# A change to a kernel

A Trainium2 kernel in raw Bass. Each change is traced through the code before it is run; then its result is given, and at the end why.

## The inputs

From the reference program:

~~~python
D_MODEL = 1024
BATCH = 1
SEQ = 256
DEPTH = 2
GRID_W = 64
CTX_LEN = 256
LN_EPS = 1e-5
D_CONV = 512
CONV_WIDTH = 31
N_Q_HEADS = 8
N_KV_HEADS = 2
HEAD_DIM = 64
WINDOW = 128
BLOCK = 128
ROPE_BASE = 10000.0
D_ATTN = N_Q_HEADS * HEAD_DIM
D_KV = N_KV_HEADS * HEAD_DIM
N_MLSTM_HEADS = 4
MLSTM_HEAD_DIM = 128
D_MLSTM = N_MLSTM_HEADS * MLSTM_HEAD_DIM
CHUNK = 64
N_GATE_COLS = 2 * 2 * N_MLSTM_HEADS
N_BRANCHES = 3
IN_SPLITS = (2 * D_CONV, D_ATTN, D_KV, D_KV, D_MLSTM, D_MLSTM, D_MLSTM, D_MLSTM, N_GATE_COLS, N_BRANCHES * D_MODEL)
D_IN = 2 * D_CONV + D_ATTN + 2 * D_KV + 4 * D_MLSTM + N_GATE_COLS + N_BRANCHES * D_MODEL
N_EXPERTS = 16
N_GROUPS = 4
EXPERTS_PER_GROUP = N_EXPERTS // N_GROUPS
TOP_K = 2
D_EXPERT = 512
kernel_name = "hybrid_conv_swa_mlstm_moe_dit"
_drawn_inputs = setup_inputs
def setup_inputs(seed: int = 0) -> dict:
    key = jax.random.key(seed)
    ks = iter(jax.random.split(key, 40))
    f32 = jnp.float32
    def nrm(shape, scale):
        return jax.random.normal(next(ks), shape, f32) * scale
    D = D_MODEL
    beta = (8.0 * DEPTH) ** -0.25
    f_bias = jnp.linspace(3.0, 6.0, N_MLSTM_HEADS, dtype=f32)
    ig_b = nrm((DEPTH, 2, N_MLSTM_HEADS), 0.1)
    fg_b = f_bias + nrm((DEPTH, 2, N_MLSTM_HEADS), 0.1)
    return {
        "x": nrm((BATCH, SEQ, D), 1.0),
        "c": nrm((BATCH, D), 1.0),
        "ctx": nrm((BATCH, CTX_LEN, D), 1.0),
        "c_ctx": nrm((D,), 1.0),
        "ln_in_g": 1.0 + nrm((D,), 0.02),
        "ln_in_b": nrm((D,), 0.02),
        "w_router": nrm((D, N_EXPERTS), D ** -0.5),
        "b_router": nrm((N_EXPERTS,), 0.01),
        "w_mod": nrm((DEPTH, D, 6 * D), D ** -0.5),
        "b_mod": nrm((DEPTH, 6 * D), 0.02),
        "w_in": nrm((DEPTH, D, D_IN), D ** -0.5),
        "conv_w": nrm((DEPTH, CONV_WIDTH, D_CONV), CONV_WIDTH ** -0.5),
        "conv_b": nrm((DEPTH, D_CONV), 0.02),
        "conv_ln_g": 1.0 + nrm((DEPTH, D_CONV), 0.02),
        "conv_ln_b": nrm((DEPTH, D_CONV), 0.02),
        "w_a_out": nrm((DEPTH, D_CONV, D), D_CONV ** -0.5),
        "attn_sink": nrm((DEPTH, N_Q_HEADS), 0.5),
        "w_b_out": nrm((DEPTH, D_ATTN, D), D_ATTN ** -0.5),
        "mlstm_gate_b": jnp.stack([ig_b, fg_b], axis=2),
        "mlstm_norm_g": 1.0 + nrm((DEPTH, D_MLSTM), 0.02),
        "w_c_out": nrm((DEPTH, D_MLSTM, D), D_MLSTM ** -0.5),
        "w_out": nrm((DEPTH, D, D), beta * D ** -0.5),
        "ln1_g": 1.0 + nrm((DEPTH, D), 0.02),
        "ln1_b": nrm((DEPTH, D), 0.02),
        "moe_w_gu": nrm((DEPTH, N_EXPERTS, D, 2 * D_EXPERT), D ** -0.5),
        "moe_w_dn": nrm((DEPTH, N_EXPERTS, D_EXPERT, D), beta * D_EXPERT ** -0.5),
        "ln2_g": 1.0 + nrm((DEPTH, D), 0.02),
        "ln2_b": nrm((DEPTH, D), 0.02),
    }
def setup_inputs(seed=0):
    import zlib
    import numpy as np
    out = dict(_drawn_inputs(seed))
    spreads = {}
    factors = {'conv_b': 6.042,
     'conv_ln_g': 7.382,
     'conv_ln_b': 8.0,
     'attn_sink': 22.82,
     'mlstm_norm_g': 7.351}
    for name, (base, spread) in spreads.items():
        noise = np.random.default_rng([zlib.crc32(name.encode()), seed]).standard_normal(out[name].shape)
        drawn = base * np.exp(spread * noise) if base else spread * noise
        out[name] = __import__('jax').numpy.asarray(drawn.astype(out[name].dtype))
    for name, factor in factors.items():
        out[name] = (out[name] * factor).astype(out[name].dtype)
    return out
~~~

## The kernel

This version passes the check below. Parts that the changes do not touch are left out, as marked.

~~~python
from contextlib import ExitStack
import numpy as np
import concourse.bass as bass
from concourse import mybir
F32 = mybir.dt.float32
ALU = mybir.AluOpType
ACT = mybir.ActivationFunctionType
AX_X = mybir.AxisListType.X
P = 128
D = 1024
KD = D // P
DEPTH = 2
S_LAT, S_CTX = 256, 256
T = S_LAT + S_CTX
TT = T // P
D_CONV, TAPS = 512, 31
PAD = TAPS // 2
CT = D_CONV // P
NQ, NKV, DH = 8, 2, 64
NH, MH = 4, 128
WINDOW, GRID_W, ROPE_BASE = 128, 64, 10000.0
NE, NG, EPG, DE, TOP_K = 16, 4, 4, 512, 2
FT = DE // P
EPS = 1e-5
ALPHA = (2.0 * DEPTH) ** 0.25
A_SCALE = DH ** -0.5
K_SCALE = MH ** -0.5
NEG = -1e30
NS = 6
SLOT = KD * 256
BANKS = 8
ROTATED = 7
MOD_BANK = 7
CAP = P // 4
QUAD = P // CAP
NX = KD + FT
MAX_BLOCKS = 48
NO_ROW = float(16 * T)
FIRST_GAIN = 4
C_A, C_Q, C_K, C_V = 0, 1024, 1536, 1664
C_MQ, C_MK, C_MV, C_MO, C_MG, C_BG = 1792, 2304, 2816, 3328, 3840, 3856
SH1, SC1, G1, SH2, SC2, G2 = 0, 8, 16, 24, 32, 40
N_MOD = 6 * KD
UNITS = [(h, d) for h in range(NH) for d in range(2)]
def token_tiles(layer):
    return TT if layer < DEPTH - 1 else S_LAT // P
def attention_groups(layer):
    return [(qt, g) for qt in range(token_tiles(layer)) for g in range(NKV)]
def attention_pairs(layer):
    return [(qt, g, p) for qt, g in attention_groups(layer) for p in range(2)]
def attention_steps(layer):
    return len(attention_pairs(layer)) + 3
def key_range(qt):
    return (0, T) if qt < S_LAT // P else (S_LAT, T)
MOD_GROUPS = [
# ... lines 56 to 60 left out
MOD_HALVES = [[(m, u, half) for m, u in group for half in range(2)] for group in MOD_GROUPS]
MOD_ORDER = [x for halves in MOD_HALVES for x in halves]
MOD_AT = 2 * max(len(group) for group in MOD_GROUPS) - 2
TOKENS_STEP, PREP_STEP, CONTEXT_STEP = 1, 2, 4
def mod_group(m, u):
    return next(g for g, group in enumerate(MOD_GROUPS) if (m, u) in group)
def halves_to(g):
    return sum(len(halves) for halves in MOD_HALVES[:g + 1])
def gate_groups(layer):
    return (1,) if layer == 0 else (2, 3)
MOD_SPOTS = ([("mqk", t) for t in range(8)] + [("mv", c, h) for c in range(2) for h in range(2)]
             + [("mo", h) for h in range(2)] + [("step", i) for i in (0, 1)] + [("step", i) for i in range(4, 17)]
             + [("unit", i) for i in range(5)])
MOD_SPREAD = dict(zip(MOD_SPOTS, MOD_HALVES[1] + MOD_HALVES[2]))
COLUMNS_STEP, COLUMNS_UNIT = 5, len(UNITS)
def mod_at(layer, *spot):
    return MOD_SPREAD.get(spot) if layer == 0 else None
def scan_ranges(s, d, n):
    lat, ctx = (0, 2 * P), None
    if s == 0:
        full = [(P, 2 * P)] if d == 0 else []
    elif s == 1:
        full = [] if d == 0 else [(0, P)]
    elif s == 2:
        full = [lat, (3 * P, 4 * P)] if d == 0 else [lat]
    else:
        full = [lat] if d == 0 else [lat, (2 * P, 3 * P)]
    return [r for r in full if r[1] <= n]
def scan_tiles(t, d):
    return [s for s in range(TT) if s == t or any(a <= t * P < b for a, b in scan_ranges(s, d, T))]
def joined(ranges):
    out = []
    for a, b in sorted(ranges):
        if out and out[-1][1] == a:
            out[-1] = (out[-1][0], b)
        else:
            out.append((a, b))
    return out
def blocks(layer):
    tokens = token_tiles(layer) * P
    return (TOP_K * tokens - NE) // CAP + NE
def block_quads(layer):
    return (blocks(layer) + QUAD - 1) // QUAD
NORM_TILES = [TT] + [token_tiles(l) for l in range(DEPTH) for which in range(2)]
def norm_halves(w):
    return sum(NORM_TILES[:w]) // 2
def on_scalar(which, h, k, tiles):
    if which:
        return k % 2 == 1 or (tiles > 2 and h == 0)
    return h == 0
# ... lines 111 to 191 left out
def route_constants():
    p = np.arange(P)[:, None]
    blocks_from = np.broadcast_to(CAP * np.arange(MAX_BLOCKS + 1)[None, :], (P, MAX_BLOCKS + 1))
    places = np.broadcast_to(np.arange(S_LAT)[None, :], (P, S_LAT))
    token = p + P * np.arange(TT)[None, :]
    block_row = np.broadcast_to(np.concatenate([np.arange(MAX_BLOCKS), CAP * np.arange(1, QUAD * TT)])[None, :],
                                (P, MAX_BLOCKS + QUAD * TT - 1))
    rows = [np.stack([token + 1, 2 * token + c + 1, 0 * token], 2).reshape(P, 3 * TT) for c in range(2)]
    return np.concatenate([blocks_from, places, *rows, p // CAP - QUAD, block_row], 1).astype(np.float32)
# ... lines 201 to 232 left out
def build(nc, a, out):
    order, place = psum_order()
    with ExitStack() as ctx:
        def sb(name, shape):
            return ctx.enter_context(nc.sbuf_tensor(name, shape, F32))
        H = sb("H", [P, TT, D])
        uT = sb("uT", [P, KD, T])
# ... lines 240 to 252 left out
        ident = sb("ident", [P, P])
        perm = sb("perm", [P, P])
        before = sb("before", [P, P])
# ... lines 256 to 264 left out
        cwT = sb("cwT", [P, DEPTH, CT, TAPS])
# ... lines 266 to 303 left out
        x_row = ctx.enter_context(nc.sbuf_tensor("x_row", [P, MAX_BLOCKS // QUAD], mybir.dt.uint32))
        y_row = ctx.enter_context(nc.sbuf_tensor("y_row", [P, MAX_BLOCKS], mybir.dt.uint32))
        expert_id = ctx.enter_context(nc.sbuf_tensor("expert_id", [1, MAX_BLOCKS], mybir.dt.int32))
        blocks_to = ctx.enter_context(nc.sbuf_tensor("blocks_to", [1, NE], mybir.dt.int32))
        n_blocks = [blocks(l) for l in range(DEPTH)]
        n_quads = [block_quads(l) for l in range(DEPTH)]
        us = nc.dram_tensor("us", [T, D], F32).ap()
        ys = nc.dram_tensor("ys", [T * TOP_K * QUAD, D // QUAD], F32).ap()
# ... lines 312 to 369 left out
        def ln_rows_of(w):
            return (ln_g, ln_b) if w % 2 == 0 else g_rows
# ... lines 372 to 386 left out
        psum = [ctx.enter_context(nc.psum_tensor(f"psum{b}", [P, 512], F32)) for b in range(BANKS)]
        def sem(name):
            return ctx.enter_context(nc.semaphore(name))
        ready = [sem(f"psum_ready{b}") for b in range(ROTATED)]
        drained = [sem(f"psum_drained{b}") for b in range(ROTATED)]
# ... lines 392 to 404 left out
        ln_var, ln_std = sem("ln_var"), sem("ln_std")
# ... lines 406 to 417 left out
        G_BANK, D_BANK, H_BANK, X_BANK = (0, 1), (2, 3), (4, 5), (6, 7)
        quads_ready = [sem(f"quad_transposes_ready{i}") for i in range(2)]
        quads_drained = [sem(f"quad_transposes_drained{i}") for i in range(2)]
# ... lines 421 to 437 left out
        def bank(*key):
            return psum[place[key][0]]
        def wait_ready(eng, *key):
            eng.wait_ge(ready[place[key][0]], place[key][1] + 1)
        def wait_bank(pe, *key):
            if place[key][1] > 0:
                pe.wait_ge(drained[place[key][0]], place[key][1])
        def wait_drained(eng, *key):
            eng.wait_ge(drained[place[key][0]], place[key][1] + 1)
        def ready_of(*key):
            return ready[place[key][0]]
        def drained_of(*key):
            return drained[place[key][0]]
        blk_base = [sum(n_blocks[:l]) for l in range(DEPTH)]
        quad_base = [sum(n_quads[:l]) for l in range(DEPTH)]
        def up_bank(l, b):
            return psum[G_BANK[b % 2]][:, 0:2 * P]
        def down_bank(l, b):
            return psum[D_BANK[0 if l else b % 2]][:, 0:2 * P]
        def hidden_bank(l, b):
            return psum[D_BANK[1] if l else H_BANK[b % 2]][:, 0:P]
        def quad_bank(l, p, i):
            return psum[D_BANK[1]] if l and p else psum[X_BANK[i]]
        def token_bank(t, q):
            return psum[QUAD + q][:, t * 2 * P:(t + 1) * 2 * P]
        def quads_before(l, u):
            return sum((n - 1 + u) // 2 for n in n_quads[:l])
        def stores_before(l, u):
            return sum((n + 1 - u) // 2 for n in n_blocks[:l])
# ... lines 467 to 471 left out
        def slot8(s):
            return ring[:, s, :].rearrange("p (k n) -> p k n", k=KD)
        def slot4(s):
            return ring[:, s, :].rearrange("p (k n) -> p k n", k=FT)
        def slot_wide(s):
            return ring[:, s, :].rearrange("p (k n) -> p k n", k=4)
# ... lines 478 to 480 left out
            def used(key, last):
                stream.append((key, ready_of(*last), place[last][1] + 1))
            def used_modulation(x):
                if x:
                    stream.append((("mod",) + x, mod_used, MOD_ORDER.index(x) + 1))
# ... lines 486 to 523 left out
        def slot_of(*key):
            return index[key] % NS
        def wait_slot(eng, *key):
            n = index[key]
            layers_before = sum(index[("expert", l, 0)] < n for l in range(DEPTH))
            eng.wait_ge(loaded[n % NS], 32 * (n // NS + 1 - layers_before))
# ... lines 530 to 563 left out
        SETUP, SMALL, FIRST_SMALL = 16 * len(setup), 16 * len(small), 16 * len(first_small)
        @block.sync
        def _(sp):
# ... lines 567 to 600 left out
            def load_when_free(key):
                n = index[key]
                if key == ("a", 1, 0):
                    for t in range(2):
                        sp.wait_ge(gathered[t], 16)
                if n >= NS:
                    sp.wait_ge(stream[n - NS][1], stream[n - NS][2])
                load(key)
            def expert_parts(l):
                gu = a["moe_w_gu"][l].rearrange("e (p k) n -> k e p n", k=KD)
                dn = a["moe_w_dn"][l].rearrange("e (x p) n -> x e p n", x=FT)
                return [gu[x] for x in range(KD)] + [dn[x] for x in range(FT)]
            def stage_first_parts(l):
                wait_ready(sp, "yb", l, KD - 1)
                parts = expert_parts(l)
                for x in range(4):
                    sp.dma_start(staging[x], parts[x][1]).then_inc(w_staged[x], 16)
            def load_expert(l):
# ... lines 619 to 625 left out
                for e in range(1, NE):
                    for x in range(4 if e == 1 else 0, NX):
# ... lines 628 to 631 left out
                        elif x == 8:
                            sp.wait_ge(quads_ready[1], quad_base[l] + 1)
                            for t in range(nt):
                                sp.wait_ge(us_stored[t], 16 * (l + 1))
# ... lines 636 to 660 left out
        def _(pool):
            def load_norm_rows(w):
                pool.wait_ge(rows_used, w)
                for x, dst in zip("gb", ln_rows_of(w)):
                    pool.dma_start(dst, a[f"ln{2 - w % 2}_{x}"][(w - 1) // 2].partition_broadcast(P))\
                        .then_inc(ln_loaded, 16)
            def dispatch_and_collect(l):
# ... lines 668 to 675 left out
                def gather_quad(p):
                    if p >= 3:
                        pool.wait_ge(quads_ready[1], quad_base[l] + p - 1)
                    pool.indirect_dma_start(x_blk[:, p % 2, :], None, us, bass.IndirectOffsetOnAxis(x_row[:, p:p + 1], 0),
                                            bounds_check=T - 1, oob_is_err=False)\
                        .then_inc(quad_loaded[p % 2], 16)
# ... lines 682 to 688 left out
                def block_to_token(b):
                    if b >= 2:
                        pool.wait_ge(block_added, QUAD * (b - 1))
                    nc.gpsimd.tensor_scalar(to_token[:, b % 2, :], latent_row, x_row_f[:, b:b + 1], w_slot[:, b:b + 1],
                                            ALU.is_equal, ALU.mult).then_inc(to_token_ready, 1)
                def hidden(b):
                    u = b % 2
                    pool.wait_ge(silu_ready, base + b + 1)
                    if b >= 2:
                        pool.wait_ge(hidT_ready, base + b - 1)
                    nc.gpsimd.tensor_tensor(hid_blk[:, u, :], gated_blk[:, u, :], silu_blk[:, u, :], ALU.mult)\
                        .then_inc(up_drained, 1)
# ... lines 701 to 729 left out
                pool.dma_start(dst, src).then_inc(setup_loaded, 16)
            for l in range(DEPTH):
                if l:
                    wait_ready(pool, "ig", l - 1)
                else:
                    pool.wait_ge(wgate_cleared, 1)
                pool.dma_start(wgate[:, :, 0:16], win[l][:, :, C_MG:C_MG + 16]).then_inc(wgate_loaded, 16)
                pool.wait_ge(hn_ready, l + 1)
                pool.dma_start(route_row, a["k_route"]).then_inc(route_row_loaded, 16)
                wait_drained(pool, "out", l, 3, token_tiles(l) // 2 - 1)
                load_norm_rows(2 * l + 1)
                dispatch_and_collect(l)
            pool.wait_ge(ln_loaded, 32 * (1 + 2 * DEPTH))
            for h in range(2):
                pool.wait_ge(x_loaded[h], 16)
            pool.wait_ge(wgate_loaded, 16 * DEPTH)
            pool.wait_ge(setup_loaded, SETUP)
        u_base = lambda l, which: 4 * (2 * l + which)
        pairs_done = [0, len(attention_pairs(0))]
        groups_done = [0, len(attention_groups(0))]
        @block.tensor
        def _(pe):
            def mm(dst, lhsT, rhs, start=True, stop=True):
                return nc.tensor.matmul(dst, lhsT, rhs, start=start, stop=stop)
            def done(ins, *key):
                ins.then_inc(ready_of(*key), 1)
            pe.wait_ge(c_rows_loaded, FIRST_SMALL)
            done(nc.tensor.transpose(bank("c")[:, 0:16], c_rows, ident[0:16, 0:16]), "c")
            def small_rows_to_columns():
                pe.wait_ge(rows_loaded, SMALL)
                wait_bank(pe, "prep")
                prep = bank("prep")
                n_small = N_MOD + 12
                for l in range(DEPTH):
                    nc.tensor.transpose(prep[:, l * n_small:(l + 1) * n_small], small_rows[:, l, :],
                                        ident[0:n_small, 0:n_small])
                for l in range(DEPTH):
                    for j in range(CT):
                        o = 136 + (l * CT + j) * TAPS
                        nc.tensor.transpose(prep[:, o:o + TAPS], cw_rows[:, l, j * P:(j + 1) * P], ident[0:TAPS, 0:TAPS])
                done(nc.tensor.transpose(prep[:, 384:384 + 32 * DEPTH], norm_rows, ident[0:32 * DEPTH, 0:32 * DEPTH]),
                     "prep")
            for l in range(DEPTH):
                nt = token_tiles(l)
                n = nt * P
                def modulation(x):
                    if x is None:
                        return
                    m, u, half = x
                    g = mod_group(m, u)
                    s = MOD_GROUPS[g].index((m, u))
                    wait_slot(pe, "mod", *x)
                    if g and (s, half) == (0, 0):
                        pe.wait_ge(mod_kept, g)
                    w = slot_wide(slot_of("mod", *x))
                    for q in range(4):
                        last = mm(psum[MOD_BANK][32 * q:32 * q + 32, :],
                                  cT[:, 4 * half + q, MOD_AT - 2 * s:MOD_AT - 2 * s + 32], w[:, q, :],
                                  (s, half) == (0, 0), (s, half) == (len(MOD_GROUPS[g]) - 1, 1))
                    last.then_inc(mod_used, 1)
                def modulation_columns(g):
                    pe.wait_ge(mod_kept, g + 1)
                    wait_bank(pe, "modt", g)
                    c = 2 * len(MOD_GROUPS[g])
                    for j in range(4):
                        last = mm(bank("modt", g)[:, j * c:(j + 1) * c], mod_rows[:, j * P:(j + 1) * P], select[:, 0:c])
                    done(last, "modt", g)
                def transposes(which, h, first=0, last_k=KD // 2):
                    pe.wait_ge(h_ready, 2 * (norm_halves(2 * l + which) + h + 1))
                    for k in range(first, last_k):
                        key = ("tr2" if which else "tr1", l, h, k)
                        wait_bank(pe, *key)
                        for i in range(4):
                            t, c = 2 * h + i % 2, 2 * k + i // 2
                            last = nc.tensor.transpose(bank(*key)[:, i * P:(i + 1) * P], H[:, t, c * P:(c + 1) * P],
                                                       ident[:, :])
                        done(last, *key)
                if l == 0:
                    pe.wait_ge(c_ready, 1)
                    for s, x in enumerate(MOD_HALVES[0]):
                        if s == PREP_STEP:
                            small_rows_to_columns()
                        if s == TOKENS_STEP:
                            transposes(0, 0)
                        if s == CONTEXT_STEP:
                            transposes(0, 1, 0, 2)
                        modulation(x)
                    modulation_columns(0)
                    transposes(0, 1, 2)
                else:
                    transposes(0, 0)
                def inputs_ready(h):
                    for k in range(KD // 2):
                        wait_drained(pe, "tr1", l, h, k)
                def by_channel(w, cols, width, *key):
                    wait_bank(pe, *key)
                    for k in range(KD):
                        if key == ("val", l, 0) and k % 2 == 0:
                            for h in range(width // 256):
                                wait_drained(pe, "tr1", l, h, k // 2)
                        last = mm(bank(*key)[:, 0:width], w[:, k, cols:cols + P], uT[:, k, 0:width], k == 0, k == KD - 1)
                    done(last, *key)
                for j in range(CT):
                    wait_slot(pe, "a", l, j)
                    w = slot8(slot_of("a", l, j))
                    by_channel(w, 0, n, "val", l, j)
                    by_channel(w, P, n, "gate", l, j)
                    if l and j == 0:
                        transposes(0, 1)
                if l:
                    inputs_ready(1)
                wait_slot(pe, "v", l)
                w = slot8(slot_of("v", l))
                wait_bank(pe, "v", l)
                for t in range(TT):
                    for k in range(KD):
                        last = mm(bank("v", l)[:, t * P:(t + 1) * P], uT[:, k, t * P:(t + 1) * P], w[:, k, 0:P],
                                  k == 0, k == KD - 1)
                done(last, "v", l)
                pe.wait_ge(setup_loaded, SETUP)
                pe.wait_ge(wgate_loaded, 16 * (l + 1))
                wait_bank(pe, "ig", l)
                for k in range(KD):
                    q = 32 * (k % 4)
                    last = mm(bank("ig", l)[q:q + 32, :], wgate[:, k, :], uT[:, k, :], k < 4, k >= 4)
                done(last, "ig", l)
                wait_slot(pe, "kk", l)
                by_channel(slot8(slot_of("kk", l)), 0, T, "qk", l, 4)
                wait_drained(pe, "ig", l)
                wait_bank(pe, "igs", l)
                done(mm(bank("igs", l)[:, :], gate_select[:, :], gate_sums), "igs", l)
                for c in range(2):
                    wait_slot(pe, "q", l, c)
                    for g in range(2):
                        by_channel(slot8(slot_of("q", l, c)), g * P, n, "qk", l, 2 * c + g)
                for t in range(5):
                    wait_drained(pe, "qk", l, t)
                    wait_bank(pe, "perm", l, t)
                    done(mm(bank("perm", l, t)[:, 0:S_LAT], perm[:, :], qkT[:, t, 0:S_LAT]), "perm", l, t)
                for c in range(4):
                    wait_slot(pe, "mqk", l, c)
# ... lines 871 to 873 left out
                def by_token(kind, c, tiles):
                    wait_slot(pe, kind, l, c)
                    w = slot8(slot_of(kind, l, c))
                    for h in range(tiles // 2):
                        wait_bank(pe, kind, l, c, h)
                        for t in (2 * h, 2 * h + 1):
                            for k in range(KD):
                                last = mm(bank(kind, l, c, h)[:, (t % 2) * 256:(t % 2 + 1) * 256],
                                          uT[:, k, t * P:(t + 1) * P], w[:, k, :], k == 0, k == KD - 1)
                        done(last, kind, l, c, h)
                        if kind == "mv":
# ... lines 885 to 887 left out
                def conv_norm(key, src):
                    wait_bank(pe, key, l)
                    for j in range(CT):
                        last = mm(bank(key, l)[:, 0:n], ones_mean[:, :], src[:, j, 0:n], j == 0, j == CT - 1)
                    done(last, key, l)
                by_token("mv", 0, TT)
# ... lines 894 to 901 left out
                def scores(i):
                    qt, g, p = pairs[i]
                    k0, k1 = key_range(qt)
                    for u in range(2):
                        wait_bank(pe, "S", l, i, u)
                    for u in range(2):
                        r = slice(DH * u, DH * u + DH)
                        done(mm(bank("S", l, i, u)[:, k0:k1], qkT[r, 2 * g + p, qt * P:(qt + 1) * P],
                                qkT[r, 4 + g, k0:k1]), "S", l, i, u)
                def outputs_of_group(x):
# ... lines 912 to 919 left out
                    for p in range(2):
                        for u in range(2):
                            mm(b[u * DH:(u + 1) * DH, (2 + p) * P:(3 + p) * P],
                               a_rden[:, x % 2, 2 * p + u:2 * p + u + 1].broadcast_to([P, DH]), ident[:, :])
                    for kt in range(k0 // P, k1 // P):
                        for u in range(2):
                            last = mm(b[u * DH:(u + 1) * DH, 0:2 * P], v_tok[:, kt, g * DH:(g + 1) * DH],
                                      pT_buf[x % 2][:, kt, u * 2 * P:(u + 1) * 2 * P], kt == k0 // P, kt == k1 // P - 1)
                    done(last, "PV", l, x)
# ... lines 929 to 961 left out
                def maxima_rows(i):
                    h, d = UNITS[i]
                    wait_bank(pe, "bm", l, i)
                    done(mm(bank("bm", l, i)[:, 0:n], ident[0:64, 32 * d + h:32 * d + h + 1].broadcast_to([64, P]),
                            negM_tok[:, 0:n]), "bm", l, i)
                def key_queries(h):
                    for s in range(TT):
                        wait_bank(pe, "kq", l, h, s)
                        done(mm(bank("kq", l, h, s)[:, 0:n], mqk[:, NH + h, s * P:(s + 1) * P], mqk[:, h, 0:n]),
                             "kq", l, h, s)
                def weighted_values(i):
# ... lines 973 to 977 left out
                    for half in range(nt // 2):
                        wait_bank(pe, "hv", l, i, half)
                        for t in (2 * half, 2 * half + 1):
                            tiles = scan_tiles(t, d)
                            for s in tiles:
                                o = (t % 2) * (MH + 1)
                                last = mm(bank("hv", l, i, half)[:, o:o + MH + 1],
                                          w_buf[:, 4 * (i % 2) + s, t * P:(t + 1) * P],
                                          mv_tok[:, s, h, :], s == tiles[0], s == tiles[-1])
# ... lines 987 to 1001 left out
                def branch_gates(j):
                    for b in ("bga", "bgb", "bgc"):
                        if j % 2 == 0:
                            wait_slot(pe, b, l, j // 2)
                        by_channel(slot8(slot_of(b, l, j // 2)), (j % 2) * P, n, b, l, j)
                branch_gates(0)
                pe.wait_ge(hn_ready, l + 1)
                for h in range(NH):
                    wait_bank(pe, "yc", l, h)
                    for t in range(nt):
                        last = nc.tensor.transpose(bank("yc", l, h)[:, t * P:(t + 1) * P], hacc[:, t, h, :], ident[:, :])
                    done(last, "yc", l, h)
                pe.wait_ge(ya_ready, CT * (l + 1))
                wait_drained(pe, "PV", l, len(groups) - 1)
                for j in range(KD):
# ... lines 1017 to 1023 left out
                    for key, w, k0, y, y0 in (("ya", wab, 0, yab, 0), ("yb", wab, 4, yab, 4), ("yc_", wc, 0, yc, 0)):
# ... lines 1025 to 1028 left out
                        for k in range(4):
                            last = mm(bank(key, l, j)[:, 0:n], w[:, k0 + k, cols:cols + P], y[:, y0 + k, 0:n],
                                      k == 0, k == 3)
                        done(last, key, l, j)
                def gate_rows(which, first):
                    for g in gate_groups(l):
                        wait_drained(pe, "modt", g)
                    for c in range(nt):
                        key = ("g1" if which == 0 else "g2", l, c)
                        wait_bank(pe, *key)
                        for j in range(4):
                            last = mm(bank(*key)[:, j * P:(j + 1) * P],
                                      modT[:, l, first + 4 * (c % 2) + j, c // 2:c // 2 + 1].broadcast_to([P, P]),
                                      ident[:, :])
                        done(last, *key)
                gate_rows(0, G1)
                pe.wait_ge(merged_ready, KD * (l + 1))
                for h in range(nt // 2):
                    for c in range(4):
# ... lines 1048 to 1051 left out
                        for t in (2 * h, 2 * h + 1):
                            for k in range(KD):
                                last = mm(bank("out", l, c, h)[:, (t % 2) * 256:(t % 2 + 1) * 256],
                                          merged[:, k, t * P:(t + 1) * P], w[:, k, :], k == 0, k == KD - 1)
                        done(last, "out", l, c, h)
                def natural(t):
                    for c in range(2):
                        wait_bank(pe, "nat", l, t, c)
                        for k in range(4):
                            last = nc.tensor.transpose(bank("nat", l, t, c)[:, k * P:(k + 1) * P],
                                                       uT[:, 4 * c + k, t * P:(t + 1) * P], ident[:, :])
                        done(last, "nat", l, t, c)
                for h in range(nt // 2):
                    transposes(1, h)
                    if h:
                        natural(0)
                    key = ("router", l, h)
                    wait_bank(pe, *key)
                    for k in range(KD):
                        if k % 2 == 0:
                            wait_drained(pe, "tr2", l, h, k // 2)
                        q = 32 * (k % 4)
                        last = mm(bank(*key)[q:q + 32, 0:256], wrouter[:, k, :], uT[:, k, h * 256:(h + 1) * 256],
                                  k < 4, k >= 4)
                    done(last, *key)
                for x in range(nt // 2):
                    wait_drained(pe, "router", l, x)
                wait_bank(pe, "scores", l)
                for t in range(nt):
                    last = mm(bank("scores", l)[:, t * NE:(t + 1) * NE], router_rows[:, t * P:(t + 1) * P],
                              select[:, 0:NE])
                done(last, "scores", l)
                for t in range(nt // 2 - 1, nt):
                    natural(t)
                if l == 0:
                    modulation(MOD_HALVES[3][0])
                else:
                    gate_rows(1, G2)
                pe.wait_ge(picked, l + 1)
                wait_bank(pe, "count", l)
                b = bank("count", l)
                mm(b[:, 0:(nt + 1) * NE], before[:, :], r_rank[:, 0:nt + 1, :].rearrange("p t e -> p (t e)"), True, False)
                for s in range(1, nt + 1):
                    last = mm(b[:, s * NE:(nt + 1) * NE], ones_mean[:, :],
                              r_rank[:, 0:nt + 1 - s, :].rearrange("p t e -> p (t e)"), False, s == nt)
                done(last, "count", l)
                if l == 0:
                    for x in MOD_HALVES[3][1:]:
                        modulation(x)
                def uses_until(key):
                    uses = {}
                    for x in order[:order.index(key) + 1]:
                        uses[place[x][0]] = place[x][1] + 1
                    return uses
                def first_quad():
                    pe.wait_ge(first_told, l + 1)
                    for t in range(nt):
                        for c in range(2):
                            wait_drained(pe, "nat", l, t, c)
                    pe.wait_ge(drained[X_BANK[0]], uses_until(("count", l))[X_BANK[0]])
                    if l == 0:
                        pe.wait_ge(mod_kept, len(MOD_GROUPS))
                    for i in range(2):
                        if quad_base[l]:
                            pe.wait_ge(quads_drained[i], quad_base[l])
                        for k in range(4):
                            for t in range(nt):
                                last = mm(psum[X_BANK[i]][:, k * P:(k + 1) * P],
                                          u_nat[:, t, (4 * i + k) * P:(4 * i + k + 1) * P], first_slots[:, t, :],
                                          t == 0, t == nt - 1)
                        last.then_inc(quads_ready[i], 1)
                first_quad()
                pe.wait_ge(told_ready, l + 1)
                wait_bank(pe, "table", l)
                for c in range(2):
                    for t in range(nt):
                        for q in range(QUAD):
                            last = mm(bank("table", l)[q * CAP:(q + 1) * CAP, 0:3 * MAX_BLOCKS], in_place[:, c, t, :],
                                      told[:, c, t, :, :].rearrange("p s b -> p (s b)"), (c, t) == (0, 0),
                                      (c, t) == (1, nt - 1))
                done(last, "table", l)
                if l == 0:
                    modulation_columns(3)
                final = uses_until(("modt", 3) if l == 0 else ("table", l))
                pe.wait_ge(drained[G_BANK[0]], final[G_BANK[0]])
                nb, nquad = n_blocks[l], n_quads[l]
                base, qbase = blk_base[l], quad_base[l]
                def quad_transposes(p, i):
                    u = p % 2
                    pe.wait_ge(quad_loaded[u], 16 * (quads_before(l, u) + (p + 1) // 2))
                    pe.wait_ge(quads_drained[i], qbase + p)
                    if l:
                        pe.wait_ge(quads_drained[1 - i], qbase + p + i)
                        pe.wait_ge(hidT_drained, base + QUAD * (p - 1) + 1 + i)
                    for k in range(4):
                        last = nc.tensor.transpose(quad_bank(l, p, i)[:, k * P:(k + 1) * P],
                                                   x_blk[:, u, (4 * i + k) * P:(4 * i + k + 1) * P], ident[:, :])
                    last.then_inc(quads_ready[i], 1)
                def part(x):
                    return ring[:, index[("expert", l, x // 2)] % NS, (x % 2) * D:(x % 2 + 1) * D]
                def up(b, pieces, loads):
                    for k in pieces:
                        pe.wait_ge(w_loaded[k], loads)
                        w = part(k).rearrange("p (g n) -> p g n", g=2)
                        for q in range(QUAD):
                            last = mm(up_bank(l, b)[q * CAP:(q + 1) * CAP, :],
                                      xT_blk[:, (b // QUAD) % 2, k, (b % QUAD) * CAP:(b % QUAD + 1) * CAP],
                                      w[:, :, q * P:(q + 1) * P], k == 0, k == KD - 1)
                        last.then_inc(w_used[k], 1)
                def hidden_transposes(b):
                    pe.wait_ge(up_drained, base + b + 1)
                    if l:
                        pe.wait_ge(hidT_drained, base + b)
                        for i in range(2):
                            pe.wait_ge(quads_drained[i], qbase + min((b + QUAD - 1 - i) // QUAD, nquad - 1) + 1)
                    elif b >= 2:
                        pe.wait_ge(hidT_drained, b - 1)
                    nc.tensor.transpose(hidden_bank(l, b), hid_blk[:, b % 2, :], ident[:, :])\
                        .then_inc(hidT_ready, 1)
                def down(b, loads):
# ... lines 1172 to 1176 left out
                    for x in range(FT):
                        pe.wait_ge(w_loaded[KD + x], loads)
                        for q in range(QUAD):
                            last = mm(down_bank(l, b)[q * CAP:(q + 1) * CAP, :],
                                      hT_blk[:, b % 2, x * CAP:(x + 1) * CAP],
                                      part(KD + x)[:, q * 2 * P:(q + 1) * 2 * P], x == 0, x == FT - 1)
                        last.then_inc(w_used[KD + x], 1)
                def add_to_tokens(b):
                    pe.wait_ge(down_drained, base + b + 1)
                    pe.wait_ge(to_token_ready, b + 1)
                    for t in range(nt):
                        for q in range(QUAD):
                            rows = slice(q * CAP, (q + 1) * CAP)
                            last = mm(token_bank(t, q), to_token[rows, b % 2, t * P:(t + 1) * P], y_blk[rows, b % 2, :],
                                      (b, t) == (0, 0), (b, t) == (nb - 1, nt - 1))
                            if t == nt - 1:
                                last.then_inc(block_added, 1)
                pe.wait_ge(counted, l + 1)
                loads = None
                for b in range(nb + 1):
# ... lines 1197 to 1199 left out
                    if b < nb:
                        e = pe.value_load(expert_id[0:1, b:b + 1], min_val=0, max_val=NE - 1)
                        loads = e * 16 + 16 * (NE * l + 1)
                        if b % QUAD == 0:
                            for i in range(2):
                                pe.wait_ge(quads_drained[i], qbase + b // QUAD + 1)
                        if base + b >= 2:
                            pe.wait_ge(up_drained, base + b - 1)
                        up(b, (0, 1, 2, 3), loads)
                        if b == 0:
                            for bk, use in final.items():
                                pe.wait_ge(drained[bk], use)
                    if b:
                        hidden_transposes(b - 1)
# ... lines 1214 to 1227 left out
        def _(act):
            chain = [0]
            def link(ins):
                chain[0] += 1
                ins.then_inc(act_chain, 1)
                act.wait_ge(act_chain, chain[0])
# ... lines 1234 to 1238 left out
            def norm_std(w, h):
                act.wait_ge(ln_var, norm_halves(w) + h + 1)
                f(sd[:, 2 * h:2 * h + 2], mv[:, 2 * h:2 * h + 2, 1], ACT.Sqrt, bias=eps[:, :]).then_inc(ln_std, 1)
            act.wait_ge(consts_set, 1)
            norm_std(0, 0)
            for l in range(DEPTH):
                nt = token_tiles(l)
                n = nt * P
                def keep_rows(g):
                    act.wait_ge(mod_used, halves_to(g))
                    if g:
                        wait_ready(act, "modt", g - 1)
                    f(mod_rows, psum[MOD_BANK][:, :], ACT.Copy).then_inc(mod_kept, 1)
                if l == 0:
                    norm_std(0, 1)
                    keep_rows(0)
                def modulate(which, h, k):
                    key = ("tr2" if which else "tr1", l, h, k)
                    if not on_scalar(which, h, k, nt if which else TT):
                        return
                    wait_ready(act, *key)
                    for c in range(2):
                        x = 2 * k + c
                        last = f(uT[:, x, h * 256:(h + 1) * 256], bank(*key)[:, c * 256:(c + 1) * 256], ACT.Identity,
                                 bias=fold[:, 2 * l + which, 1, x, h:h + 1], scale=fold[:, 2 * l + which, 0, x, h:h + 1])
                    last.then_inc(drained_of(*key), 1)
# ... lines 1265 to 1285 left out
                def natural(t):
                    for c in range(2):
                        wait_ready(act, "nat", l, t, c)
                        f(u_nat[:, t, :].rearrange("p (k r) -> p r k", k=KD)[:, c * 64:(c + 1) * 64, :],
                          bank("nat", l, t, c)[:, :].rearrange("p (r k) -> p r k", k=KD), ACT.Copy)\
                            .then_inc(drained_of("nat", l, t, c), 1)
# ... lines 1292 to 1315 left out
                def values(c):
                    for h in range(TT // 2):
                        wait_ready(act, "mv", l, c, h)
                        key = ("mv", l, c, h)
                        f(mv_tok[:, 2 * h:2 * h + 2, 2 * c:2 * c + 2, 0:MH],
                          bank(*key)[:, :].rearrange("p (t g d) -> p t g d", t=2, g=2), ACT.Copy)\
                            .then_inc(drained_of(*key), 1)
                def output_gates(c):
                    for h in range(nt // 2):
                        key = ("mo", l, c, h)
                        wait_ready(act, *key)
                        f(mo_tok[:, 2 * h:2 * h + 2, 2 * c:2 * c + 2, :],
                          bank(*key)[:, :].rearrange("p (t g d) -> p t g d", t=2, g=2), ACT.Copy if c else ACT.Sigmoid)\
                            .then_inc(drained_of(*key), 1)
# ... lines 1330 to 1347 left out
                def probs(i):
                    qt, g, p = pairs[i]
                    k0, k1 = key_range(qt)
                    act.wait_ge(s_ready, pairs_done[l] + i + 1)
                    for u in range(2):
                        f(probs_buf[i % 2][u][:, k0:k1], bank("S", l, i, u)[:, k0:k1], ACT.Exp, scale=A_SCALE,
                          bias=a_neg[:, i % 4, u:u + 1], accum_out=a_sum[:, (i // 2) % 2, 2 * p + u:2 * p + u + 1])\
                            .then_inc(drained_of("S", l, i, u), 1)
                    f(a_ez[:, (i // 2) % 2, 2 * p:2 * p + 2], a_z[:, i % 4, :], ACT.Exp).then_inc(p_exp, 1)
# ... lines 1357 to 1414 left out
                def gate_rows(which):
                    for c in range(nt // 2 * 2):
                        key = ("g1" if which == 0 else "g2", l, c)
                        wait_ready(act, *key)
                        dst = g2_last if which and l else g_rows[c // 2]
                        f(dst[:, (c % 2) * 512:(c % 2 + 1) * 512], bank(*key)[:, :], ACT.Copy)\
                            .then_inc(drained_of(*key), 1)
# ... lines 1422 to 1434 left out
                def quad_copy(p, i):
                    act.wait_ge(quads_ready[i], qbase + p + 1)
                    if p >= 2:
                        act.wait_ge(up_ready, base + QUAD * (p - 1))
                    f(xT_blk[:, p % 2, 4 * i:4 * i + 4, :], quad_bank(l, p, i)[:, :].rearrange("p (k t) -> p k t", k=4), ACT.Copy)\
                        .then_inc(quads_drained[i], 1)
                def hidden_copy(b):
                    act.wait_ge(hidT_ready, base + b + 1)
                    if b >= 2:
                        act.wait_ge(down_ready, base + b - 1)
                    f(hT_blk[:, b % 2, :], hidden_bank(l, b), ACT.Copy).then_inc(hidT_drained, 1)
                def silu(b):
                    act.wait_ge(up_ready, base + b + 1)
                    if b >= 2:
                        act.wait_ge(up_drained, base + b - 1)
                    f(silu_blk[:, b % 2, :], up_bank(l, b)[:, 0:P], ACT.Silu)
                    f(gated_blk[:, b % 2, :], up_bank(l, b)[:, P:2 * P], ACT.Copy).then_inc(silu_ready, 1)
                def output(b):
                    act.wait_ge(down_ready, base + b + 1)
                    u = b % 2
                    if l:
                        if b >= 2:
                            act.wait_ge(block_added, QUAD * (b - 1))
                        f(y_blk[:, u, :], down_bank(l, b), ACT.Copy).then_inc(down_drained, 1)
                        return
                    if b >= 2:
                        act.wait_ge(y_stored[u], 16 * (b // 2))
                    f(y_blk[:, u, :], down_bank(l, b), ACT.Copy, scale=w_slot[:, b:b + 1]).then_inc(down_drained, 1)
# ... lines 1463 to 1482 left out
            for t in range(2):
                act.wait_ge(ln_var, norm_halves(2 * DEPTH) + t + 1)
                f(sd[:, t:t + 1], mv[:, t:t + 1, 1], ACT.Sqrt, bias=eps[:, :]).then_inc(ln_std, 1)
        @block.vector
        def _(dve):
            v = nc.vector
            chain = [0]
            def link(ins):
                chain[0] += 1
                ins.then_inc(dve_chain, 1)
                dve.wait_ge(dve_chain, chain[0])
# ... lines 1494 to 1505 left out
            def statistics(t):
                v.bn_stats(st[:, t, 0:6], H[:, t, 0:512])
                link(v.bn_stats(st[:, t, 6:12], H[:, t, 512:1024]))
                return v.bn_aggr(mv[:, t, :], st[:, t, :])
            def norm_half(w, h):
                pair = (2 * h, 2 * h + 1)
                for t in pair:
                    last = statistics(t)
                last.then_inc(ln_var, 1)
                dve.wait_ge(ln_std, norm_halves(w) + h + 1)
                link(v.reciprocal(rstd[:, 2 * h:2 * h + 2], sd[:, 2 * h:2 * h + 2]))
                for t in pair:
                    v.tensor_scalar(H[:, t, :], H[:, t, :], mv[:, t, 0:1], rstd[:, t:t + 1], ALU.subtract, ALU.mult)\
                        .then_inc(h_ready, 1)
            def gain_and_bias(w, t):
                l, which = divmod(w, 2)
                g_row, b_row = ln_rows_of(w)
                dve.wait_ge(ln_loaded, 32 * (w + 1))
                wait_ready(dve, "tr2" if which else "tr1", l, t // 2, KD // 2 - 1)
                dve.wait_ge(h_ready, 2 * (norm_halves(w) + t // 2 + 1))
                link(v.scalar_tensor_tensor(H[:, t, :], H[:, t, :], ALPHA, g_row, ALU.mult, ALU.mult))
                ins = v.scalar_tensor_tensor(H[:, t, :], b_row, ALPHA, H[:, t, :], ALU.mult, ALU.add)
# ... lines 1528 to 1532 left out
            def fold_norm(w):
                l, which = divmod(w, 2)
                sh, sc = (SH1, SC1) if which == 0 else (SH2, SC2)
                scale, shift = modT[:, l, sc:sc + KD, :], modT[:, l, sh:sh + KD, :]
                g, b = (lnT[:, w, i, :].unsqueeze(2).broadcast_to([P, KD, 2]) for i in range(2))
                v.tensor_tensor(fold[:, w, 0, :, :], scale, g, ALU.mult)
                link(v.tensor_tensor(fold[:, w, 1, :, :], scale, b, ALU.mult))
                v.tensor_tensor(fold[:, w, 1, :, :], fold[:, w, 1, :, :], shift, ALU.add).then_inc(folded, 1)
# ... lines 1541 to 1553 left out
            for l in range(DEPTH):
# ... lines 1555 to 1557 left out
                def modulation(g):
                    wait_ready(dve, "modt", g)
                    group = MOD_GROUPS[g]
                    cols = bank("modt", g)[:, 0:8 * len(group)].rearrange("p (j s c) -> p j s c", j=4, c=2)
                    runs = [s for s in range(len(group)) if s == 0 or group[s][1] != group[s - 1][1] + 1]
                    for s0, s1 in zip(runs, runs[1:] + [len(group)]):
                        m, u = group[s0]
                        x = slice(4 * u, 4 * (u + s1 - s0))
                        last = v.tensor_tensor(modT[:, m, x, :].rearrange("p (s j) c -> p j s c", j=4), cols[:, :, s0:s1, :],
                                               smallT[:, m, x].rearrange("p (s j) -> p j s", j=4).unsqueeze(3)
                                               .broadcast_to([P, 4, s1 - s0, 2]), ALU.add)
                    last.then_inc(drained_of("modt", g), 1)
# ... lines 1570 to 1634 left out
                def reorder(dst, src, back):
                    lat, ctx_ = (slice(0, S_LAT), slice(S_LAT, T))
                    rev_lat, rev_ctx = slice(S_LAT - 1, None, -1), slice(T - 1, S_LAT - 1, -1)
                    if back:
                        v.tensor_copy(dst[0:32, lat], src[0:32, ctx_])
                        v.tensor_copy(dst[0:32, ctx_], src[0:32, lat])
                        v.tensor_copy(dst[32:64, lat], src[32:64, rev_ctx])
                        return v.tensor_copy(dst[32:64, ctx_], src[32:64, rev_lat])
                    v.tensor_copy(dst[0:32, lat], src[0:32, ctx_])
                    v.tensor_copy(dst[0:32, ctx_], src[0:32, lat])
                    v.tensor_copy(dst[32:64, lat], src[32:64, rev_ctx])
                    return v.tensor_copy(dst[32:64, ctx_], src[32:64, rev_lat])
# ... lines 1647 to 1684 left out
                def denominators(x):
                    dve.wait_ge(p_exp, pairs_done[l] + 2 * x + 2)
                    link(v.tensor_tensor(a_den[:, x % 2, :], a_sum[:, x % 2, :], a_ez[:, x % 2, :], ALU.add))
                    v.reciprocal(a_rden[:, x % 2, :], a_den[:, x % 2, :]).then_inc(rden_ready, 1)
# ... lines 1689 to 1708 left out
                def triangles(i):
                    h, d = UNITS[i]
                    wait_ready(dve, "bm", l, i)
                    if i >= 2:
                        wait_drained(dve, "bm", l, i - 2)
                    v.tensor_tensor(tri_buf[:, i % 2, 0:nt, :], bank("bm", l, i)[:, 0:n].rearrange("p (s t) -> p s t", s=nt),
                                    tri[:, d:d + 1, :].broadcast_to([P, nt, P]), ALU.add).then_inc(tri_ready, 1)
# ... lines 1716 to 1862 left out
                dve.wait_ge(route_row_loaded, 16 * (l + 1))
                wait_ready(dve, "count", l)
                v.tensor_scalar(r_cnt[:, 0:(nt + 1) * NE], bank("count", l)[:, 0:(nt + 1) * NE], float(D_CONV), None,
                                ALU.mult).then_inc(drained_of("count", l), 1)
                wait_drained(dve, "count", l)
                total = r_cnt[:, nt * NE:(nt + 1) * NE]
                nb, steps = n_blocks[l], nt * P // CAP - 1
# ... lines 1870 to 1917 left out
                last.then_inc(told_ready, 1)
                dve.wait_ge(quads_ready[1], quad_base[l] + 1)
                v.tensor_copy(xT_blk[:, 0, 4:8, :], psum[X_BANK[1]][:, :].rearrange("p (k t) -> p k t", k=4))\
                    .then_inc(quads_drained[1], 1)
                wait_ready(dve, "table", l)
                v.tensor_copy(table, bank("table", l)[:, 0:3 * MAX_BLOCKS]).then_inc(drained_of("table", l), 1)
# ... lines 1924 to 1967 left out
            for t in range(2):
                add_experts(t)
                statistics(t).then_inc(ln_var, 1)
            dve.wait_ge(ln_loaded, 32 * (2 * DEPTH + 1))
            for t in range(2):
                dve.wait_ge(ln_var, norm_halves(2 * DEPTH) + t + 1)
                link(v.scalar_tensor_tensor(H[:, t, :], H[:, t, :], mv[:, t, 0:1], ln_g, ALU.subtract, ALU.mult))
                dve.wait_ge(ln_std, norm_halves(2 * DEPTH) + t + 1)
                link(v.reciprocal(rstd[:, t:t + 1], sd[:, t:t + 1]))
                v.scalar_tensor_tensor(H[:, t, :], H[:, t, :], rstd[:, t:t + 1], ln_b, ALU.mult, ALU.add).then_inc(h_ready, 1)
INPUTS = ["x", "c", "ctx", "c_ctx", "ln_in_g", "ln_in_b", "w_router", "b_router", "w_mod", "b_mod", "w_in", "conv_w",
          "conv_b", "conv_ln_g", "conv_ln_b", "w_a_out", "attn_sink", "w_b_out", "mlstm_gate_b", "mlstm_norm_g",
          "w_c_out", "w_out", "ln1_g", "ln1_b", "moe_w_gu", "moe_w_dn", "ln2_g", "ln2_b"]
def kernel(**inputs):
# ... lines 1982 to 1987 left out
    for name, value in host.items():
        arrays[f"in_{name}"] = value
        aps[name] = nc.dram_tensor(f"in_{name}", value.shape, mybir.dt.from_np(value.dtype), kind="ExternalInput").ap()
    out = nc.dram_tensor("out", (1, S_LAT, D), F32, kind="ExternalOutput").ap()
# ... lines 1992 to 1995 left out
~~~

## The check

Each version is built for the chip and then run in the instruction-level simulator with its race detector on. The run must end, and the outputs must be finite and agree with the reference within bounds. A version can fail by a data race, a semaphore race, a deadlock, NaN or inf, wrong values, a read of memory that it has not written, or a refusal by the build. The simulator fills memory that was never written with NaN and refuses most reads of bytes that still belong to an earlier tile. The race detector takes semaphore waits and drains, with what follows from them, as order. Queue order serves between TensorE's matmuls and transposes, except in the row-tile case below; on another engine it does not order a compute instruction's write after an earlier compute instruction's read, whatever the distance. It also counts as data races, when nothing orders them, two engines on one PSUM bank and 32-partition quadrant, reads included; two matmuls from different row tiles of one tiling mode into one bank and quadrant; and two Pool instructions in which different Q7 cores both read or both write the same 16 partitions, the cores being counted from each operand's start partition. A wait on an engine's compute instruction covers its earlier compute instructions. Most reads of SBUF or PSUM bytes last written under another tensor's name are refused, padding included.

## Change 1, to the kernel above

~~~diff
--- before.py
+++ after.py
@@ -1104,6 +1104,9 @@
                         uses[place[x][0]] = place[x][1] + 1
                     return uses
                 def first_quad():
+                    pe.wait_ge(quads_drained[1], quad_base[l])
+                    for x in range(2 if l == 0 else 5):
+                        mm(psum[X_BANK[1]][:, :], ident[:, :], uT[:, x, :])
                     pe.wait_ge(first_told, l + 1)
                     for t in range(nt):
                         for c in range(2):
~~~

### Trace

1. The diff has one hunk, at the top of `first_quad()` on the tensor queue.
   - It adds `pe.wait_ge(quads_drained[1], quad_base[l])`.
   - It adds 2 matmuls (layer 0) or 5 (layer 1) into `psum[X_BANK[1]][:, :]`. Stationary operand: `ident`. Moving operand: `uT[:, x, :]`. `start` and `stop` are both True by default, and no semaphore is incremented.
   - The touched bank is `X_BANK[1]` = 7. No tag, slot or shape changes.

2. Operands. `ident` is [128,128] and `uT[:, x, :]` is [128, T] = [128, 512], both F32 in SBUF. The output is [128,512] fp32 = 2048 bytes, exactly one bank, so the shape is legal. The index x reaches at most 4, below KD = 8. Legality closes.

3. Are the `uT` bytes written? In layer 0, `tr1` and then `tr2` results fill all 512 columns for every k, and the router matmuls waited `wait_drained(pe, "tr2", l, h, k // 2)` for both halves. In layer 1 `nt` = 2, so `tr2` covers columns 0:256. Columns 256:512 come from layer 1's `tr1` of half 1; `inputs_ready(1)` orders those writes before this point. The reads find finite, ordered data.

4. The new wait. `quad_base[0]` = 0, so in layer 0 `wait_ge(quads_drained[1], 0)` passes at once and orders nothing. In layer 1, `quad_base[1]` = n_quads[0]. blocks(0) = (2·512 − 16)//32 + 16 = 31 + 16 = 47, so block_quads(0) = 12 and the wait is for 12. The layer-0 loop already waits `quads_drained[i] >= qbase + b // QUAD + 1`, which at b = 44 is 12. The count is therefore reachable and no deadlock arises.

5. Who else uses bank 7? `MOD_BANK = 7` and `ROTATED = 7`, so banks 0 to 6 rotate and bank 7 has no `ready`/`drained` pair. Its layer-0 users before `first_quad` are the modulation matmuls, `psum[MOD_BANK][32 * q:32 * q + 32, :]`, and the ScalarE copy in `keep_rows(g)`: `f(mod_rows, psum[MOD_BANK][:, :], ACT.Copy).then_inc(mod_kept, 1)`.

6. Tensor queue in layer 0 just before the hunk. `modulation(MOD_HALVES[3][0])` waits `mod_kept >= 3` and begins group 3 in bank 7. The `count` matmuls follow. Then comes `for x in MOD_HALVES[3][1:]: modulation(x)`; each half waits only on its weight slot and ends in `last.then_inc(mod_used, 1)`. `uses_until` is only defined there. Next is `first_quad()`. Previously, before any bank-7 write, it ran `pe.wait_ge(first_told, 1)`, the `nat` drains, the bank-6 drain, and for l = 0 `pe.wait_ge(mod_kept, len(MOD_GROUPS))`.

7. Is anything between the last modulation matmul and the new ones waiting for the ScalarE copy of group 3? The only wait is for `quads_drained[1] >= 0`, already true. `keep_rows(3)` can start only at `mod_used >= halves_to(3)`, which the last modulation matmul supplies. After that increment the tensor queue moves straight to the two added matmuls, while ScalarE reads all 128 partitions and 512 columns of bank 7. The wait that separated them, on `mod_kept`, now stands after the new writes.

8. Could another chain order the copy first? The last `mod_used` increment comes from the instruction immediately before the added matmuls, and the copy needs it. The tensor engine executes no wait satisfied by anything after that copy. Could the copy instead wait for the added matmuls? They increment nothing. In principle a later increment could cover them, such as `quads_ready[0]`, but that sits behind `wait_ge(mod_kept, len(MOD_GROUPS))`, which needs the copy itself. Neither direction is ordered. The call to `keep_rows(3)` is on a left-out line, but the `mod_kept` wait in `modulation_columns(3)` requires it, and its body is printed.

9. Consequence in the data. The first added matmul has `start=True`, so it overwrites the finished group-3 sums with rows of `uT`. If it lands before the copy, `mod_rows` holds wrong modulation rows, which feed `modulation_columns(3)`, `modT` and layer 1's gates. The Trainium skill's PSUM page also says that a TensorE write beside a ScalarE read on one bank and quadrant is a collision, reported as an error, with the reader mostly getting wrong data.

10. Layer 1. Bank 7 was last used in layer 0 by quad transposes drained into `xT_blk`; `quads_drained[1] >= 12` covers those reads. The matmuls here are harmless: `first_quad` rewrites the bank with `t == 0` as start. Same-queue matmul order holds, and these are full-row tiles, so no row-tile conflict appears.

11. Weighing. The unordered pair in layer 0, tensor writes to bank 7 against ScalarE's read of the group-3 sums, exists on every schedule and is met before any output comparison. Wrong values would be its later effect. No deadlock, refusal or unwritten read was found. The forecast is a data race reported on PSUM bank 7 in layer 0.

Verdict before the run: it fails with a data race (chance of passing: 3 in 100).

### Result

The version failed with a data race.

~~~text
PsumBankConflict: PSUM bank conflict (core 0): Activation READ(psum7) and the earlier PE WRITE(psum7) both use PSUM bank 7, partitions 0-31, and nothing orders them: the earlier instruction is PE instruction #1457 and engine Activation is only synchronized with PE instructions through #1455.
Prior Instruction I-3755 :  PE Matmult out=[dt.float32@psum7_set:[[512, 128], [1, 512]]] in=[dt.float32@uT_set+512:[[4096, 128], [1, 512]], dt.float32@ident_set:[[128, 128], [1, 128]]] start_tensor_calc=True stop_tensor_calc=True tile_size=(128, 128) tile_position=(0, 0) 
Current Instruction I-12521 : ACT Activation wait:S[psum_ready4]>=33 out=[dt.float32@upad_set+1024:[[2288, 128], [1, 512]]] in=[dt.float32@psum7_set:[[512, 128], [1, 512]], 0, 1, 0] func=ActivationFunctionType.Copy  update:S[modulation_rows_kept]++1
~~~

## Trying a fix

Step 7 found it: PE #1457, reading `uT_set+512` (x = 1), is an added matmul on bank 7; Activation's copy, synchronized only through #1455, is `keep_rows(3)`. The repair tried here puts `mod_kept >= len(MOD_GROUPS)` before these matmuls, still ahead of `first_told`.

~~~diff
--- before.py
+++ after.py
@@ -1106,4 +1106,6 @@
                 def first_quad():
                     pe.wait_ge(quads_drained[1], quad_base[l])
+                    if l == 0:
+                        pe.wait_ge(mod_kept, len(MOD_GROUPS))
                     for x in range(2 if l == 0 else 5):
                         mm(psum[X_BANK[1]][:, :], ident[:, :], uT[:, x, :])
~~~

The copy of group 3 completes before the tensor queue overwrites bank 7. The same count was already awaited a few lines later with no tensor increment between, so no deadlock is added. Layer 1 has its own wait for 12 drains. The remaining risk is a left-out line that reuses `uT` bytes once the `nat` transposes have read them, which the first fault could have hidden. Chance of passing: 85 in 100.

The patched version failed with a data race.

~~~text
RaceCondition: Single-core race (core 0)
WRITE(uT) without proper synchronization with prior op READ(uT) which is PE instruction #1456, but this WRITE is only synchronized with PE instructions through #1455. The current op is SDMA packets on HWDGE queue of SP (qSPDynamicHW) engines 0,1,2,3,4,5,6,7,8,9,10,11,12,13,14,15 (#196 on engine 0).
Prior Instruction I-3755 :  PE Matmult wait:S[modulation_rows_kept]>=4 out=[dt.float32@psum7_set:[[512, 128], [1, 512]]] in=[dt.float32@uT_set:[[4096, 128], [1, 512]], dt.float32@ident_set:[[128, 128], [1, 128]]] start_tensor_calc=True stop_tensor_calc=True tile_size=(128, 128) tile_position=(0, 0) 
[cut]
~~~

### A second try, on top of the first

The bank conflict is gone; another fault that it hid now shows. PE #1456, the x = 0 added matmul, reads `uT` (its wait is `modulation_rows_kept` >= 4), and an SP DMA writes `uT` while synchronized with PE only through #1455. The message is cut after the PE instruction. Before the change the last printed `uT` readers in a layer were the `natural` transposes, so SP likely reuses those bytes for expert parts (the lines are left out); the added `uT[:, x, :]` reads outlive that release. One repair is a moving operand that stays owned. `u_nat` qualifies: `first_quad` itself reads it later, so every correct overwrite already follows later tensor instructions. Its `nat` drains must then precede the added reads, and the index must stay below `nt`, which is 2 in layer 1.

~~~diff
--- before.py
+++ after.py
@@ -1106,12 +1106,12 @@
                 def first_quad():
                     pe.wait_ge(quads_drained[1], quad_base[l])
+                    for t in range(nt):
+                        for c in range(2):
+                            wait_drained(pe, "nat", l, t, c)
                     if l == 0:
                         pe.wait_ge(mod_kept, len(MOD_GROUPS))
                     for x in range(2 if l == 0 else 5):
-                        mm(psum[X_BANK[1]][:, :], ident[:, :], uT[:, x, :])
+                        mm(psum[X_BANK[1]][:, :], ident[:, :], u_nat[:, x % nt, 0:4 * P])
                     pe.wait_ge(first_told, l + 1)
-                    for t in range(nt):
-                        for c in range(2):
-                            wait_drained(pe, "nat", l, t, c)
                     pe.wait_ge(drained[X_BANK[0]], uses_until(("count", l))[X_BANK[0]])
                     if l == 0:
~~~

No added read touches `uT`, so its reuse keeps the order it had. The `nat` drains finish every `u_nat` tile first, and later real reads of the same columns protect them. The moved waits pass no tensor increment, so they add no deadlock. Bank 7 stays guarded by `mod_kept` and `quads_drained`. What remains is a surprise in the left-out declaration of `u_nat`, which the printed slices make unlikely. Chance of passing: 93 in 100.

The patched version passed the check.

The run confirms that group 3's copy is ordered before the bank-7 writes and that the `u_nat` reads race with nothing; it was not run on a chip. Both faults are cured, and the filler stays ahead of `first_told`. Given up is its overlap with the `nat` drains and, in layer 0, with the group-3 copy. That SP reuses `uT` for expert parts remains a guess at left-out lines; the passing run does not show what the DMA carries.

## Why change 1 failed

The deciding rule is in the PSUM page of the Trainium skill and in the first message: two engines on one bank and 32-partition quadrant need an order. In the passing kernel `pe.wait_ge(mod_kept, len(MOD_GROUPS))` stood before every write that followed group 3 in bank 7. A chip would be harmed too: the page gives an error and mostly wrong reads for a collision, and by the code a matmul that lands before the copy overwrites the sums. Not run on a chip.

The second run shows a fault of its own in the same added line. A buffer may be overwritten only after its last read, and a write ordered behind the earlier readers need not be ordered behind a reader added later. Nothing in the printed tensor code after the `natural` transposes had read `uT` in that layer before the change, so the DMA's existing order was enough. By the code this second race would spoil only the filler's products, which `first_quad` overwrites with `t == 0` as start.

The trace in hindsight. The forecast was right about the reported fault. Steps 6 and 7 decided it: they listed the waits between the last group-3 matmul and the added ones, found only the empty one, and saw `mod_kept` left behind the new writes. Step 8 tested the opposite order as well.

The trace missed a second fault. Step 3 asked whether the `uT` bytes had been written, not whether something later overwrites them without waiting for the new reads, so its closing claim that the reads find ordered data does not hold; the first try's run, once the bank conflict was gone, reported that race. The first try's forecast had named the risk.

The recount gives 47 blocks and 12 quads in layer 0, a wait of 0 and then 12, and `mod_kept` at 3 before group 3.

The call of `keep_rows(3)` stands on a left-out line, which step 8 says; the result settles it, since the blamed ScalarE Copy updates `modulation_rows_kept`. The wrong values of step 9 were not observed. Step 10 calls the layer 1 matmuls harmless after looking at bank 7 alone; no run reached a verdict on their `uT` reads, and the patched version passed with those reads gone.

To carry over. When filler matmuls are placed ahead of existing waits, list every engine that still reads or writes the target PSUM bank and check that some wait orders its access before the new write; a wait whose threshold is 0 in the first layer orders nothing there. Then check the operands in both directions: that they are written, and that whatever overwrites them next is ordered after the new reads as well.
